# A change to a kernel

A Trainium2 kernel in raw Bass for eight cores. Each change is traced through the code before it is run; then its result is given, and at the end why.

## The reference

~~~python
import jax, jax.numpy as jnp
from jax import lax
import numpy as np
D_MODEL = 1024
BATCH = 4
SEQ = 4096
DEPTH = 1
N_HEADS_A = 8
HEAD_DIM_A = 64
V_DIM_A = 2 * HEAD_DIM_A
QK_WIDTH_A = N_HEADS_A * 2 * HEAD_DIM_A
WIDTH_A = N_HEADS_A * V_DIM_A
Q_BLOCK = 128
CHUNK = 128
N_GROUPS_B = 8
GROUP_DIM_B = 128
WIDTH_B = N_GROUPS_B * GROUP_DIM_B
SECTION_SIZES = (QK_WIDTH_A, QK_WIDTH_A, WIDTH_A, WIDTH_A, WIDTH_B, WIDTH_B, WIDTH_B, D_MODEL, D_MODEL)
IN_WIDTH = 3 * QK_WIDTH_A + WIDTH_A + 3 * WIDTH_B + 2 * D_MODEL
EPS = 1e-6
SUBLN_EPS = 1e-5
NEG_INF = -1e30
def rms_norm(x, g, eps=EPS):
    xf = x.astype(jnp.float32)
    y = xf * lax.rsqrt(jnp.mean(xf * xf, axis=-1, keepdims=True) + eps)
    return (y * g.astype(jnp.float32)).astype(x.dtype)
def layer_norm(x, g, b, eps=EPS):
    xf = x.astype(jnp.float32)
    mu = jnp.mean(xf, axis=-1, keepdims=True)
    var = jnp.mean(jnp.square(xf - mu), axis=-1, keepdims=True)
    y = (xf - mu) * lax.rsqrt(var + eps)
    return (y * g.astype(jnp.float32) + b.astype(jnp.float32)).astype(x.dtype)
def alibi_slopes(n_heads):
    return 2.0 ** (-8.0 * jnp.arange(1, n_heads + 1, dtype=jnp.float32) / n_heads)
def diff_attention(q, k, v, lam, slopes):
    B, S, H, _, dh = q.shape
    nb = S // Q_BLOCK
    scale = HEAD_DIM_A ** -0.5
    q_blocks = q.reshape(B, nb, Q_BLOCK, H, 2, dh).transpose(1, 0, 2, 3, 4, 5)
    k_pos = jnp.arange(S)
    def one_block(args):
        qi, i = args
        q_pos = i * Q_BLOCK + jnp.arange(Q_BLOCK)
        dist_i = q_pos[:, None] - k_pos[None, :]
        causal = dist_i >= 0
        s = jnp.einsum('bqhmd,bkhmd->bhmqk', qi, k,
                       preferred_element_type=jnp.float32) * scale
        s = s - slopes[None, :, None, None, None] * dist_i.astype(jnp.float32)
        s = jnp.where(causal, s, NEG_INF)
        p = jax.nn.softmax(s, axis=-1)
        a = p[:, :, 0] - lam * p[:, :, 1]
        return jnp.einsum('bhqk,bkhe->bqhe', a.astype(v.dtype), v)
    o = lax.map(one_block, (q_blocks, jnp.arange(nb)))
    return o.transpose(1, 0, 2, 3, 4).reshape(B, S, H, v.shape[-1])
def spatial_gating(u, vb, ln_g, ln_b, w_s, b_s):
    B, S, _ = u.shape
    nc = S // CHUNK
    vn = layer_norm(vb, ln_g, ln_b)
    vr = vn.reshape(B, nc, CHUNK, N_GROUPS_B, GROUP_DIM_B)
    tri = jnp.tril(jnp.ones((CHUNK, CHUNK), dtype=w_s.dtype))
    w_causal = w_s * tri[None]
    mixed = jnp.einsum('gts,bcsgd->bctgd', w_causal, vr) + b_s.T[None, None, :, :, None]
    return u * mixed.reshape(B, S, WIDTH_B)
def setup_inputs(seed: int = 0) -> dict:
    key = jax.random.key(seed)
    ks = jax.random.split(key, 20)
    f32 = jnp.float32
    nrm = lambda k, shp, s: jax.random.normal(k, shp, f32) * s
    return {
        "x": jax.random.normal(ks[0], (BATCH, SEQ, D_MODEL), f32),
        "norm_g": 1.0 + nrm(ks[1], (DEPTH, D_MODEL), 0.02),
        "w_in": nrm(ks[2], (DEPTH, D_MODEL, IN_WIDTH), D_MODEL ** -0.5),
        "lam_q1": nrm(ks[3], (DEPTH, HEAD_DIM_A), 0.1),
        "lam_k1": nrm(ks[4], (DEPTH, HEAD_DIM_A), 0.1),
        "lam_q2": nrm(ks[5], (DEPTH, HEAD_DIM_A), 0.1),
        "lam_k2": nrm(ks[6], (DEPTH, HEAD_DIM_A), 0.1),
        "subln_g": 1.0 + nrm(ks[7], (DEPTH, V_DIM_A), 0.02),
        "ln_b_g": 1.0 + nrm(ks[8], (DEPTH, WIDTH_B), 0.02),
        "ln_b_b": nrm(ks[9], (DEPTH, WIDTH_B), 0.02),
        "w_s": nrm(ks[10], (DEPTH, N_GROUPS_B, CHUNK, CHUNK), CHUNK ** -0.5),
        "b_s": 1.0 + nrm(ks[11], (DEPTH, N_GROUPS_B, CHUNK), 0.02),
        "w_a": nrm(ks[12], (DEPTH, WIDTH_A, D_MODEL), WIDTH_A ** -0.5),
        "w_b": nrm(ks[13], (DEPTH, WIDTH_B, D_MODEL), WIDTH_B ** -0.5),
        "w_out": nrm(ks[14], (DEPTH, D_MODEL, D_MODEL), D_MODEL ** -0.5),
        "final_g": 1.0 + nrm(ks[15], (D_MODEL,), 0.02),
    }
def reference(x, norm_g, w_in, lam_q1, lam_k1, lam_q2, lam_k2, subln_g, ln_b_g, ln_b_b,
              w_s, b_s, w_a, w_b, w_out, final_g):
    B, S, D = x.shape
    slopes = alibi_slopes(N_HEADS_A)
    split_idx = [int(i) for i in np.cumsum(SECTION_SIZES)[:-1]]
    for l in range(DEPTH):
        h = rms_norm(x, norm_g[l])
        proj = jnp.einsum('bsd,dc->bsc', h, w_in[l])
        q, k, v, z_a, u, vb, z_b, g_a, g_b = jnp.split(proj, split_idx, axis=-1)
        lam_init = 0.8 - 0.6 * np.exp(-0.3 * l)
        lam = (jnp.exp(jnp.sum(lam_q1[l].astype(jnp.float32) * lam_k1[l].astype(jnp.float32)))
               - jnp.exp(jnp.sum(lam_q2[l].astype(jnp.float32) * lam_k2[l].astype(jnp.float32)))
               + lam_init)
        qh = q.reshape(B, S, N_HEADS_A, 2, HEAD_DIM_A)
        kh = k.reshape(B, S, N_HEADS_A, 2, HEAD_DIM_A)
        vh = v.reshape(B, S, N_HEADS_A, V_DIM_A)
        o = diff_attention(qh, kh, vh, lam, slopes)
        o = rms_norm(o, subln_g[l], SUBLN_EPS) * (1.0 - lam_init)
        y_a = o.reshape(B, S, WIDTH_A) * jax.nn.silu(z_a)
        y_b = spatial_gating(jax.nn.gelu(u), jax.nn.gelu(vb), ln_b_g[l], ln_b_b[l],
                             w_s[l], b_s[l]) * jax.nn.silu(z_b)
        merged = (jax.nn.sigmoid(g_a) * jnp.einsum('bsc,cd->bsd', y_a, w_a[l])
                  + jax.nn.sigmoid(g_b) * jnp.einsum('bsc,cd->bsd', y_b, w_b[l]))
        x = x + jnp.einsum('bsd,de->bse', merged, w_out[l])
    return rms_norm(x, final_g)
~~~

## The kernel

This version passes the check below. Parts that the changes do not touch are left out, as marked.

~~~python
import contextlib
import numpy as np
import ml_dtypes
import concourse.bass as bass
import concourse.mybir as mybir
from concourse.bass_utils import run_bass_kernel_spmd
F32 = mybir.dt.float32
BF16 = mybir.dt.bfloat16
I32 = mybir.dt.int32
AF = mybir.ActivationFunctionType
ALU = mybir.AluOpType
NPBF = ml_dtypes.bfloat16
D = 1024
SEQ = 4096
NB = 32
NOWN = 16
NH = 8
EPS = 1e-6
SUBLN_EPS = 1e-5
LAM_INIT = 0.8 - 0.6 * 1.0
# ... lines 21 to 62 stand in the diff
    def use(key, b):
        table[key] = (b, filled[b])
# ... lines 65 to 91 left out
        for half in range(2):
# ... lines 93 to 102 left out
def build_nc():
    nc = bass.Bass("TRN2", target_bir_lowering=False)
    def din(name, shape, dt=F32):
        return nc.dram_tensor(name, list(shape), dt, kind="ExternalInput").ap()
    x_d = din("x", [SEQ, D])
    w_in_d = din("w_in", [D, 9 * D])
# ... lines 109 to 111 left out
    ng_d = din("norm_g", [D])
    fg_d = din("final_g", [D])
    sgc_d = din("subln_col", [128, 1])
    lng_d = din("ln_b_g", [D])
    lnb_d = din("ln_b_b", [D])
    lam_d = din("lam4", [4 * 64])
# ... lines 118 to 128 stand in the diff
    es1a = contextlib.ExitStack()
    es2 = contextlib.ExitStack()
    def sbuf(stack, name, shape, dt):
        return stack.enter_context(nc.sbuf_tensor("sb_" + name, list(shape), dt))
    def semaphore(name):
        return es.enter_context(nc.semaphore(name))
    with es:
        psall = es.enter_context(nc.psum_tensor("psall", [128, 4096], F32))
        def bank(i):
            return psall[:, i * 512:(i + 1) * 512]
        def tbank(i):
            return bank(i).bitcast(BF16)[:, 0:1024].rearrange("p (c t) -> p c t", c=8)
        hT_own = sbuf(es, "hT_own", [128, 8, NOWN * 128], BF16)
# ... lines 142 to 148 stand in the diff
        neglam = sbuf(es, "neglam", [128, 1], F32)
        ss_all = sbuf(es, "ss_all", [128, NOWN * NH], F32)
        rs_all = sbuf(es, "rs_all", [128, NOWN * NH], F32)
        rs_tmp = sbuf(es, "rs_tmp", [128, NOWN * NH], F32)
        junk = sbuf(es, "junk", [128, 1024], BF16)
        junkp = sbuf(es, "junkp", [128, 128], F32)
        with es1:
            hT_oth = sbuf(es1, "hT_oth", [128, 8, NOWN * 128], BF16)
            with es1a:
                xt = [sbuf(es1a, "xt%d" % i, [128, D], F32) for i in range(NX)]
                xs = [sbuf(es1a, "xs%d" % i, [128, D], BF16) for i in range(2)]
# ... lines 160 to 174 stand in the diff
            B3 = sbuf(es2, "B3", [128, NOWN, D], BF16)
            WB = [sbuf(es2, "wh%d" % i, [128, 8, 512], BF16) for i in range(NWB)]
# ... lines 177 to 182 left out
            tri01 = sbuf(es2, "tri01", [128, 128], F32)
# ... lines 184 to 189 left out
        MT = B3[:].rearrange("p s d -> p (s d)").rearrange("p (c t) -> p c t", c=8)
        s_const = semaphore("s_const")
# ... lines 192 to 199 stand in the diff
        s_xr = [semaphore("s_xr%d" % i) for i in range(2)]
        s_out = [semaphore("s_out%d" % i) for i in range(2)]
        s_sq = semaphore("s_sq")
# ... lines 203 to 207 left out
        s_hta = semaphore("s_hta")
        s_htd = semaphore("s_htd")
# ... lines 210 to 212 left out
        s_vones = semaphore("s_vones")
        s_proj = semaphore("s_proj")
        s_pev = semaphore("s_pev")
# ... lines 216 to 223 stand in the diff
        s_empty = [semaphore("s_empty%d" % i) for i in range(4)]
        s_wsb = semaphore("s_wsb")
        s_vbs = semaphore("s_vbs")
        s_vn = semaphore("s_vn")
        s_mix = semaphore("s_mix")
        s_unit = semaphore("s_unit")
        s_fsq = semaphore("s_fsq")
# ... lines 231 to 240 stand in the diff
                (w_a_d, 0), (w_in_d, C_GA), (w_a_d, 512), (w_in_d, C_GA + 512),
                (w_b_d, 0), (w_in_d, C_GB), (w_b_d, 512), (w_in_d, C_GB + 512),
                (w_out_d, 0), (w_out_d, 512)]
        LAST_OF = [(job, hf, NOWN - 1) for job in ("za", "vb", "u", "zb") for hf in range(2)]
        LAST_OF += [("g", br, half, 3, 3) for br in range(2) for half in range(2)]
        JOB_OF = [0, 1, 2, 3, 4, 5, 6, 7, 8, 8, 9, 9, 10, 10, 11, 11, 12, 12]
# ... lines 247 to 270 stand in the diff
                b, used = USE[("y", 0, half, tg, e4)]
# ... lines 272 to 274 left out
        def ht_done(eng, t):
            if t % 2 == 0:
                eng.wait_ge(s_hta, t // 2 + 1)
            else:
# ... lines 279 to 285 stand in the diff
            e.dma_start(out=gbc[:], in_=ng_d[:].partition_broadcast(128)).then_inc(s_gbc, 16)
            for t in range(NB):
# ... lines 288 to 301 stand in the diff
            e.dma_start(out=tC[1][:].rearrange("p (g t) -> p g t", g=8),
                        in_=wst_d.rearrange("g s t -> s g t")).then_inc(s_c2, 16)
            e.dma_start(out=tri01[:], in_=tri01_d[:, :]).then_inc(s_c2, 16)
# ... lines 305 to 313 left out
        def pool_program():
            e = nc.gpsimd
            e.wait_ge(s_hta, NOWN)
            e.wait_ge(s_htd, NOWN)
# ... lines 318 to 329 stand in the diff
                    b, used = USE[LAST_OF[JOB_OF[n - NWB]]]
                    e.wait_ge(s_full[b], used + 1)
                for ch in range(2):
                    e.dma_start(out=WB[n % NWB][:, :, ch * 256:(ch + 1) * 256],
                                in_=src[:, c0 + ch * 256:c0 + (ch + 1) * 256].rearrange(
                                    "(dc p) c -> p dc c", p=128)).then_inc(s_wh[n % NWB], 16)
# ... lines 336 to 340 left out
        def pe_program():
            e = nc.tensor
            e.wait_ge(s_const, 64)
            for t in range(NB):
                e.wait_ge(s_xs, t + 1)
                if t >= 4:
                    ht_done(e, t - 4)
# ... lines 348 to 427 stand in the diff
                    e.wait_ge(s_empty[b], used)
                for dc in range(8):
                    mm = e.matmul(bank(b), lhsT=hT_own[:, dc, s * 128:(s + 1) * 128], rhs=WB[wi][:, dc, :],
                                  start=(dc == 0), stop=(dc == 7))
                mm.then_inc(s_full[b], 1)
            def transposes(key, src):
                b, used = USE[key]
                e.wait_ge(s_empty[b], used)
                for cc in range(8):
                    mm = e.transpose(tbank(b)[:, cc, :], src[:, cc * 128:(cc + 1) * 128], ident[:])
                mm.then_inc(s_full[b], 1)
            e.wait_ge(s_wsb, 1)
            for g in range(8):
                mm = e.matmul(bank(0)[:, g:g + 1], lhsT=wsb[:, g, :], rhs=onec[:, 0:1], start=True, stop=True)
            mm.then_inc(s_full[0], 1)
# ... lines 443 to 453 left out
            for s in range(NOWN):
                e.wait_ge(s_vn, s + 1)
                for hf in range(2):
                    b, used = USE[("mix", hf, s)]
                    e.wait_ge(s_empty[b], used)
                    for g4 in range(4):
                        g = hf * 4 + g4
                        mm = e.matmul(bank(b)[:, g4 * 128:(g4 + 1) * 128], lhsT=wsb[:, g, :],
# ... lines 462 to 471 left out
            for br in range(2):
                srcT = B2 if br == 0 else B1T
                for half in range(2):
# ... lines 475 to 478 left out
                    for tg in range(4):
# ... lines 480 to 483 left out
                        for e4 in range(4):
# ... lines 485 to 493 left out
                            for dc in range(8):
                                mm = e.matmul(bank(b), lhsT=WB[wg][:, dc, e4 * 128:(e4 + 1) * 128],
# ... lines 496 to 500 left out
            for s in range(NOWN):
                wait_unit(e, 144 + 4 * (s // 4) + 3)
                for hf in range(2):
                    b, used = USE[("out", hf, s)]
                    e.wait_ge(s_empty[b], used)
                    for ec in range(8):
                        mm = e.matmul(bank(b), lhsT=MT[:, ec, s * 128:(s + 1) * 128], rhs=WB[hf][:, ec, :],
                                      start=(ec == 0), stop=(ec == 7))
                    mm.then_inc(s_full[b], 1)
        def act_program():
            e = nc.scalar
            e.wait_ge(s_lamp, 2)
            e.activation(out=lamw[:, 2:4], in_=lamw[:, 0:2], func=AF.Exp).then_inc(s_lame, 1)
            def square(t):
# ... lines 515 to 518 left out
                e.activation(out=junk[:], in_=xt[t % NX][:], func=AF.Square,
                             accum_out=st0[:, c4:c4 + 1]).then_inc(s_sq, 1)
# ... lines 521 to 524 left out
            def evict(t):
                e.wait_ge(s_tp, t + 1)
                ht, lb = hT_blk(t)
                e.activation(out=ht[:, :, lb * 128:(lb + 1) * 128], in_=tbank(t % 4),
                             func=AF.Copy).then_inc(s_hta, 1)
            for i in range(NB + 3):
                if i < NB:
                    square(i)
                if 0 <= i - 1 < NB:
                    root(i - 1)
# ... lines 535 to 551 stand in the diff
                for s in range(NOWN):
# ... lines 553 to 556 left out
                    e.activation(out=tA[a % 2][:], in_=bank(b), func=AF.Silu).then_inc(s_empty[b], 1)
                    a += 1
            for s in range(NOWN):
                b, used = USE[("ya", s)]
                e.wait_ge(s_full[b], used + 1)
                e.activation(out=B2[:, :, s * 128:(s + 1) * 128], in_=tbank(b), func=AF.Copy,
                             scale=sgc[:, 0:1]).then_inc(s_empty[b], 1)
            v = 0
            for hf in range(2):
                for s in range(NOWN):
                    b, used = USE[("vb", hf, s)]
                    c1 = 2 * s + hf
                    e.wait_ge(s_full[b], used + 1)
                    e.activation(out=B1[:, s, hf * 512:(hf + 1) * 512], in_=bank(b), func=AF.Gelu_apprx_tanh,
                                 accum_out=lst[:, c1:c1 + 1]).then_inc(s_empty[b], 1)
# ... lines 572 to 574 left out
                    e.activation(out=junk[:, 0:512], in_=B1[:, s, hf * 512:(hf + 1) * 512], func=AF.Square,
                                 accum_out=lst[:, 32 + c1:32 + c1 + 1]).then_inc(s_vbs, 1)
# ... lines 577 to 609 left out
        def dve_program():
            e = nc.vector
            steps = [0]
            def then_next(ins):
                steps[0] += 1
                ins.then_inc(s_ch, 1)
                e.wait_ge(s_ch, steps[0])
# ... lines 617 to 631 left out
            e.scalar_tensor_tensor(out=junkp[:, 0:64], in0=lamv[:, 128:192], scalar=1.0, in1=lamv[:, 192:256],
                                   op0=ALU.mult, op1=ALU.mult, accum_out=lamw[:, 1:2]).then_inc(s_lamp, 1)
# ... lines 634 to 639 left out
            def mean_square(t):
                c4 = 4 * t
                e.wait_ge(s_sq, t + 1)
                e.tensor_scalar(out=st0[:, c4 + 1:c4 + 2], in0=st0[:, c4:c4 + 1], scalar1=1.0 / D, scalar2=EPS,
                                op0=ALU.mult, op1=ALU.add).then_inc(s_ms, 1)
            def normalize(t):
                c4 = 4 * t
                e.wait_ge(s_rt, t + 1)
                e.reciprocal(out=st0[:, c4 + 3:c4 + 4], in_=st0[:, c4 + 2:c4 + 3]).then_inc(s_rc, 1)
# ... lines 649 to 651 left out
                e.scalar_tensor_tensor(out=xs[t % 2][:], in0=xt[t % NX][:], scalar=st0[:, c4 + 3:c4 + 4], in1=gbc[:],
                                       op0=ALU.mult, op1=ALU.mult).then_inc(s_xs, 1)
            def evict(t):
                e.wait_ge(s_tp, t + 1)
                ht, lb = hT_blk(t)
                e.tensor_copy(out=ht[:, :, lb * 128:(lb + 1) * 128], in_=tbank(t % 4)).then_inc(s_htd, 1)
            for i in range(NB + 3):
                if 0 <= i - 1 < NB:
                    mean_square(i - 1)
                if 0 <= i - 2 < NB:
                    normalize(i - 2)
# ... lines 663 to 721 stand in the diff
            e.memset(onec[:], 1.0).then_inc(s_rs, 1)
            e.wait_ge(s_rs, 1)
            then_next(e.memset(lst[:], 0.0))
            e.wait_ge(s_c2, 80)
            e.tensor_tensor(out=wsb[:], in0=tC[1][:].rearrange("p (g t) -> p g t", g=8),
                            in1=tri01[:, :].unsqueeze(1).to_broadcast([128, 8, 128]), op=ALU.mult).then_inc(s_wsb, 1)
            e.wait_ge(s_full[0], 1)
            e.tensor_copy(out=rwt[:], in_=bank(0)[:, 0:8]).then_inc(s_empty[0], 1)
# ... lines 730 to 736 left out
            for hf in range(2):
                for s in range(NOWN):
# ... lines 739 to 744 left out
                    e.tensor_tensor(out=o_h, in0=tA[a % 2][:], in1=tB[a % 2][:], op=ALU.mult).then_inc(s_unit, 1)
# ... lines 746 to 809 left out
            for s in range(NOWN):
# ... lines 811 to 823 left out
                e.scalar_tensor_tensor(out=xr[:], in0=xr[:], scalar=fst[:, c4 + 3:c4 + 4], in1=lng[:], op0=ALU.mult,
                                       op1=ALU.mult).then_inc(s_fo2, 1)
# ... lines 826 to 831 left out
def _core_order(p):
    own = [2 * s + p for s in range(NOWN)]
    oth = [2 * s + 1 - p for s in range(NOWN)]
    return own, oth
def make_in_maps(x, norm_g, w_in, lam_q1, lam_k1, lam_q2, lam_k2, subln_g, ln_b_g, ln_b_b, w_s, b_s, w_a, w_b, w_out,
# ... lines 837 to 845 left out
    sgc = np.ascontiguousarray(np.asarray(subln_g, f32)[0].reshape(128, 1))
    lng = np.ascontiguousarray(np.asarray(ln_b_g, f32)[0])
    lnb = np.ascontiguousarray(np.asarray(ln_b_b, f32)[0])
    lam4 = np.concatenate([np.asarray(a, f32)[0] for a in (lam_q1, lam_k1, lam_q2, lam_k2)]).astype(f32)
    wst = np.ascontiguousarray(np.asarray(w_s, f32)[0].transpose(0, 2, 1))
# ... lines 851 to 857 stand in the diff
    for c in range(8):
        b, p = c // 2, c % 2
# ... lines 860 to 886 stand in the diff
    out = np.zeros((4, SEQ, D), np.float32)
    for c in range(8):
        b, p = c // 2, c % 2
        own, _ = _core_order(p)
        r = np.asarray(results[c]["out"]).reshape(NOWN, 128, D)
        ov = out[b].reshape(NB, 128, D)
        for s, blk in enumerate(own):
# ... lines 894 to 900 left out
~~~

## The check

Each version is built for the chip and then run in the instruction-level simulator with its race detector on. The run must end, and the outputs must be finite and agree with the reference within bounds. A version can fail by a data race, a semaphore race, a deadlock, NaN or inf, wrong values, a read of memory that it has not written, or a refusal by the build. The simulator fills memory that was never written with NaN and refuses most reads of bytes that still belong to an earlier tile. The race detector takes semaphore waits and drains, with what follows from them, as order. Queue order serves between TensorE's matmuls and transposes, except in the row-tile case below; on another engine it does not order a compute instruction's write after an earlier compute instruction's read, whatever the distance. It also counts as data races, when nothing orders them, two engines on one PSUM bank and 32-partition quadrant, reads included; two matmuls from different row tiles of one tiling mode into one bank and quadrant; and two Pool instructions in which different Q7 cores both read or both write the same 16 partitions, the cores being counted from each operand's start partition. A wait on an engine's compute instruction covers its earlier compute instructions. Most reads of SBUF or PSUM bytes last written under another tensor's name are refused, padding included.

## Change 1, to the kernel above

~~~diff
--- before.py
+++ after.py
@@ -21,42 +21,71 @@
 NEG = -30000.0
 VW = 130
 NX = 5
-NP = 2
+NP = 3
 NWB = 4
 WINDOW = [2, 3, 5, 9, 16, 16, 16, 16]
 C_Q, C_K, C_V, C_ZA, C_U, C_VB, C_ZB, C_GA, C_GB = [i * 1024 for i in range(9)]
 NPROJ = 20
-def head_groups(h):
+HEADS = [7, 6, 5, 4, 3, 2, 1, 0]
+GRAIN = [64, 128, 128, 256, 512, 512, 512, 512]
+NDJ = 16
+NQUANTA = 8 * NPROJ
+def head_steps(h):
     W = WINDOW[h]
-    groups = []
+    steps = []
     for G in range(4):
         s0 = 4 * G
-        steps = []
         for j in range(max(0, s0 - (W - 1)), s0 + 4):
             lo = max(s0, j)
             hi = min(s0 + 3, j + W - 1)
             if hi < lo:
                 continue
             for which in range(2):
-                bi = j if which == 0 else NOWN + j
-                i_d = j - s0 if j >= s0 else -1
-                steps.append((bi, (lo - s0) * 128, (hi - s0 + 1) * 128, i_d, which))
-        groups.append(steps)
-    return groups
-def pulls_of(h):
-    total = sum(len(g) for g in head_groups(h))
-    if h + 1 >= NH:
-        return [0] * total
-    first = 14 if h % 2 == 1 else 0
-    span = max(1, total - 6 - first)
-    out, done = [], 0
-    for t in range(total):
-        want = done
-        if t >= first:
-            want = max(done, min(NPROJ, ((t - first + 1) * NPROJ + span - 1) // span))
-        out.append(want - done)
-        done = want
-    out[-1] += NPROJ - done
+                steps.append((G, j, which, (lo - s0) * 128, (hi - s0 + 1) * 128, j - s0 if j >= s0 else -1))
+    return steps
+def bias_column(h, kind, dj, half=0):
+    if half:
+        return 3 * NDJ * NH + 4 * kind + dj
+    return (h * 3 + kind) * NDJ + dj
+NBIAS = 3 * NDJ * NH + 12
+def segments(h, step):
+    G, j, which, c0, c1, i_d = step
+    g = GRAIN[h]
+    cuts = {c0, c1} | set(range(c0 - c0 % g + g, c1, g))
+    if which and i_d >= 0:
+        cuts |= {min(c0 + 128, c1)}
+    cuts = sorted(cuts)
+    out = []
+    for a, b in zip(cuts, cuts[1:]):
+        half = 1 if b % 128 else 0
+        block = 4 * G + (b - 1) // 128
+        if g > 128:
+            block = 4 * G + -(-b // g) * g // 128 - 1
+        kind = 2 if which and i_d >= 0 and a < c0 + 128 else which
+        out.append((a, b, bias_column(h, kind, block - j, half)))
+    return out
+def quanta_of(p):
+    steps = head_steps(HEADS[p])
+    if p + 1 == NH:
+        return [0] * len(steps)
+    pe = [0.67 * (s[4] - s[3]) / 512 for s in steps]
+    act = [sum(0.18 + 0.00167 * (b - a) for a, b, _ in segments(HEADS[p], s)) for s in steps]
+    want = [act[min(n + 1, len(steps) - 1)] - pe[n] for n in range(len(steps))]
+    low, high = 0.0, 60.0
+    for _ in range(60):
+        level = (low + high) / 2
+        if sum(max(0.0, (level + x) / 0.216) for x in want) < NQUANTA:
+            low = level
+        else:
+            high = level
+    done, owed, out = 0, 0.0, []
+    for x in want:
+        owed += max(0.0, (high + x) / 0.216)
+        n = min(int(owed + 0.5), 8 - done % 8)
+        done = min(NQUANTA, done + n)
+        owed -= n
+        out.append(done)
+    out[-1] = NQUANTA
     return out
 def psum_uses():
     table, filled = {}, [0] * 4
@@ -118,11 +147,9 @@
     wst_d = din("w_sT", [8, 128, 128])
     bst_d = din("b_sT", [128, 8])
     ident_d = din("ident", [128, 128], BF16)
-    tri_d = din("trimask", [128, 128], BF16)
-    om_d = din("omask", [128, 128], BF16)
+    tri_d = din("tri01b", [128, 128], BF16)
+    bias_d = din("bias", [128, NBIAS])
     tri01_d = din("tri01", [128, 128])
-    kaug_d = din("kaug", [NH, 4, SEQ], BF16)
-    qaug_d = din("qaug", [NH, 4, NOWN * 128], BF16)
     out_d = nc.dram_tensor("out", [NOWN * 128, D], F32, kind="ExternalOutput").ap()
     es = contextlib.ExitStack()
     es1 = contextlib.ExitStack()
@@ -142,7 +169,7 @@
         o_n = sbuf(es, "o_n", [128, NOWN, D], BF16)
         ident = sbuf(es, "ident", [128, 128], BF16)
         trim = sbuf(es, "trim", [128, 128], BF16)
-        omask = sbuf(es, "omask", [128, 128], BF16)
+        bias = sbuf(es, "bias", [128, NBIAS], F32)
         sgc = sbuf(es, "sgc", [128, 1], F32)
         lamv = sbuf(es, "lamv", [128, 4 * 64], F32)
         lamw = sbuf(es, "lamw", [128, 8], F32)
@@ -160,15 +187,15 @@
                 st0 = sbuf(es1a, "st0", [128, 4 * NB], F32)
                 gbc = sbuf(es1a, "gbc", [128, D], F32)
             V = [sbuf(es1, "V%d" % b_, [128, NB, VW], BF16) for b_ in range(2)]
-            KT = [[sbuf(es1, "KT%d_%d" % (b_, m), [128, SEQ], BF16) for m in range(2)] for b_ in range(2)]
-            QT = [[sbuf(es1, "QT%d_%d" % (b_, m), [128, NOWN * 128], BF16) for m in range(2)] for b_ in range(2)]
+            KT = [sbuf(es1, "KT%d" % b_, [128, SEQ], BF16) for b_ in range(2)]
+            QT = [sbuf(es1, "QT%d" % b_, [128, NOWN * 128], BF16) for b_ in range(2)]
             P = [sbuf(es1, "P%d" % i, [128, 2, 512], BF16) for i in range(NP)]
-            wQ = sbuf(es1, "wQ", [128, 8, 256], BF16)
-            wK = sbuf(es1, "wK", [128, 8, 256], BF16)
-            wV = sbuf(es1, "wV", [128, 8, 256], BF16)
-            fo = [sbuf(es1, "fo%d" % i, [128, 2, VW], F32) for i in range(2)]
-            fin = [sbuf(es1, "fin%d" % i, [128, 128], F32) for i in range(2)]
-            rl = [sbuf(es1, "rl%d" % i, [128, 4], F32) for i in range(2)]
+            wQ = [sbuf(es1, "wQ%d" % i, [128, 8, 256], BF16) for i in range(2)]
+            wK = [sbuf(es1, "wK%d" % i, [128, 8, 256], BF16) for i in range(2)]
+            wV = [sbuf(es1, "wV%d" % i, [128, 8, 256], BF16) for i in range(2)]
+            fo = [sbuf(es1, "fo%d" % i, [128, 8, VW], F32) for i in range(2)]
+            fin = [sbuf(es1, "fin%d" % i, [128, 4, 128], F32) for i in range(2)]
+            rl = sbuf(es1, "rl", [128, 12], F32)
         with es2:
             B1 = o_n
             B2 = sbuf(es2, "B2", [128, 8, NOWN * 128], BF16)
@@ -192,8 +219,7 @@
         s_lamv = semaphore("s_lamv")
         s_gbc = semaphore("s_gbc")
         s_x = [semaphore("s_x%d" % i) for i in range(NX)]
-        s_aug = [semaphore("s_aug%d" % i) for i in range(2)]
-        s_wqkv = [semaphore("s_w%s" % c) for c in "kqv"]
+        s_wqkv = [[semaphore("s_w%s%d" % (c, i)) for c in "kqv"] for i in range(2)]
         s_wh = [semaphore("s_wh%d" % i) for i in range(NWB)]
         s_c2 = semaphore("s_c2")
         s_fg = semaphore("s_fg")
@@ -216,8 +242,8 @@
         s_qk = semaphore("s_qk")
         s_exp = semaphore("s_exp")
         s_pv = semaphore("s_pv")
-        s_oz = semaphore("s_oz")
-        s_fo = semaphore("s_fo")
+        s_mask = semaphore("s_mask")
+        s_oc = [semaphore("s_oc%d" % i) for i in range(3)]
         s_ch = semaphore("s_ch")
         s_rs = semaphore("s_rs")
         s_full = [semaphore("s_full%d" % i) for i in range(4)]
@@ -231,10 +257,20 @@
         s_fms = semaphore("s_fms")
         s_frt = semaphore("s_frt")
         s_fo2 = semaphore("s_fo2")
-        GROUPS = [head_groups(h) for h in range(NH)]
-        NSTEP = [sum(len(g) for g in GROUPS[h]) for h in range(NH)]
-        FIRST = [sum(NSTEP[:h]) for h in range(NH + 1)]
-        PULLS = [pulls_of(h) for h in range(NH)]
+        STEPS = [(p, st) for p in range(NH) for st in head_steps(HEADS[p])]
+        DONE = [d for p in range(NH) for d in quanta_of(p)]
+        FIRST = [sum(1 for p, _ in STEPS if p < q) for q in range(NH + 1)]
+        NSTEPS = len(STEPS)
+        MASKED = [sum(1 for _, s in STEPS[:n] if s[5] >= 0 and not s[2]) for n in range(NSTEPS + 1)]
+        def group_of(n):
+            return 4 * STEPS[n][0] + STEPS[n][1][0]
+        LAST_IN, FIRST_IN = {}, {}
+        for n, (p, (G, j, which, c0, c1, i_d)) in enumerate(STEPS):
+            for i in range(c0 // 128, c1 // 128):
+                for m in range(2):
+                    ob = (2 * i + m) // 3
+                    LAST_IN[4 * p + G, ob] = n
+                    FIRST_IN.setdefault((4 * p + G, ob), n)
         USE = psum_uses()
         WSRC = [(w_in_d, C_ZA), (w_in_d, C_ZA + 512), (w_in_d, C_VB), (w_in_d, C_VB + 512),
                 (w_in_d, C_U), (w_in_d, C_U + 512), (w_in_d, C_ZB), (w_in_d, C_ZB + 512),
@@ -247,24 +283,12 @@
         def hT_blk(bi):
             return (hT_own, bi) if bi < NOWN else (hT_oth, bi - NOWN)
         def oreg(i, m):
-            if i < 3:
-                bk, off = 4 + i, m * VW
-            else:
-                bk, off = 4 + m, 2 * VW
-            return psall[:, bk * 512 + off:bk * 512 + off + VW], bk
-        def unit_bank(h, u):
-            return [7, 0, 1, 2, 3][u % 5] if h == 0 else 7
-        def unit_before(h, u):
-            if h == 0:
-                return max(0, u - 4)
-            return NPROJ * h + u
-        def last_step_of(steps, i):
-            return max(t for t, st in enumerate(steps) if st[1] <= i * 128 < st[2])
-        def finals(steps, t):
-            c0, c1 = steps[t][1], steps[t][2]
-            return [i for i in range(c0 // 128, c1 // 128) if last_step_of(steps, i) == t]
-        def finals_until(h, G):
-            return h * NOWN + 4 * G
+            r = 2 * i + m
+            return psall[:, (4 + r // 3) * 512 + (r % 3) * VW:(4 + r // 3) * 512 + (r % 3 + 1) * VW], r // 3
+        def unit_bank(p, u):
+            return [7, 0, 1, 2, 3][u % 5] if p == 0 else 7
+        def unit_before(p, u):
+            return max(0, u - 4) if p == 0 else NPROJ * p + u
         def wait_unit(eng, a):
             if 96 <= a < 128:
                 half, tg, e4 = (a - 96) // 16, (a - 96) // 4 % 4, a % 4
@@ -279,7 +303,7 @@
                 eng.wait_ge(s_htd, t // 2 + 1)
         def sp_program():
             e = nc.sync
-            for t_, d_ in ((ident, ident_d), (trim, tri_d), (omask, om_d)):
+            for t_, d_ in ((ident, ident_d), (trim, tri_d), (bias, bias_d)):
                 e.dma_start(out=t_[:], in_=d_[:, :]).then_inc(s_const, 16)
             e.dma_start(out=sgc[:], in_=sgc_d[:, :]).then_inc(s_const, 16)
             e.dma_start(out=lamv[:], in_=lam_d[:].partition_broadcast(128)).then_inc(s_lamv, 16)
@@ -288,14 +312,6 @@
                 if t >= NX:
                     e.wait_ge(s_xs, t - NX + 1)
                 e.dma_start(out=xt[t % NX][:], in_=x_d[t * 128:(t + 1) * 128, :]).then_inc(s_x[t % NX], 16)
-            e.wait_ge(s_hta, NOWN)
-            e.wait_ge(s_htd, NOWN)
-            for h in range(NH):
-                if h >= 2:
-                    e.wait_ge(s_qk, FIRST[h - 1])
-                for m in range(2):
-                    e.dma_start(out=KT[h % 2][m][64:68, :], in_=kaug_d[h]).then_inc(s_aug[h % 2], 16)
-                    e.dma_start(out=QT[h % 2][m][64:68, :], in_=qaug_d[h]).then_inc(s_aug[h % 2], 16)
             e.wait_ge(s_rs, 1)
             e.dma_start(out=lng[:], in_=lng_d[:].partition_broadcast(128)).then_inc(s_c2, 16)
             e.dma_start(out=tC[0][:], in_=lnb_d[:].partition_broadcast(128)).then_inc(s_c2, 16)
@@ -318,12 +334,22 @@
             for b_ in range(2):
                 e.memset(V[b_][:, :, 128:129], 1.0).then_inc(s_vones, 1)
                 e.memset(V[b_][:, :, 129:130], 0.0).then_inc(s_vones, 1)
-            for hp in range(NH // 2):
-                if hp:
-                    e.wait_ge(s_proj, NPROJ * 2 * hp)
-                for wt, c0, s_w in ((wK, C_K, s_wqkv[0]), (wQ, C_Q, s_wqkv[1]), (wV, C_V, s_wqkv[2])):
-                    e.dma_start(out=wt[:], in_=w_in_d[:, c0 + hp * 256:c0 + (hp + 1) * 256].rearrange(
-                        "(dc p) c -> p dc c", p=128)).then_inc(s_w, 16)
+            def pair_weights(pp):
+                hp = HEADS[2 * pp] // 2
+                for wt, c0, s_w in ((wK, C_K, 0), (wQ, C_Q, 1), (wV, C_V, 2)):
+                    e.dma_start(out=wt[pp % 2][:], in_=w_in_d[:, c0 + hp * 256:c0 + (hp + 1) * 256].rearrange(
+                        "(dc p) c -> p dc c", p=128)).then_inc(s_wqkv[pp % 2][s_w], 16)
+            pair_weights(0)
+            pair_weights(1)
+            for n, (p, (G, j, which, c0, c1, i_d)) in enumerate(STEPS):
+                if n == FIRST[p] and p in (2, 4):
+                    e.wait_ge(s_proj, NPROJ * p)
+                    pair_weights(p // 2 + 1)
+                if i_d >= 0 and not which:
+                    e.wait_ge(s_exp, n + 1)
+                    blk = P[n % NP][:, :, c0:c0 + 128]
+                    e.tensor_tensor(out=blk, in0=blk, in1=trim[:, :].unsqueeze(1).to_broadcast([128, 2, 128]),
+                                    op=ALU.mult).then_inc(s_mask, 1)
             e.wait_ge(s_rs, 1)
             for n, (src, c0) in enumerate(WSRC):
                 if n >= NWB:
@@ -348,80 +374,83 @@
                 for dc in range(8):
                     mm = e.transpose(tbank(t % 4)[:, dc, :], xs[t % 2][:, dc * 128:(dc + 1) * 128], ident[:])
                 mm.then_inc(s_tp, 1)
-            def proj_unit(h, u):
-                hh = h % 2
-                b = unit_bank(h, u)
-                n_ev = unit_before(h, u)
-                if n_ev:
-                    e.wait_ge(s_pev, n_ev)
-                if h == 0 and u == 0:
-                    e.wait_ge(s_hta, NOWN)
-                    e.wait_ge(s_htd, NOWN)
-                if hh == 0 and u in (0, 8, 12):
-                    e.wait_ge(s_wqkv[{0: 0, 8: 1, 12: 2}[u]], 16 * (h // 2 + 1))
+            def quantum(p, k):
+                u, q = divmod(k, 8)
+                w0 = HEADS[p] % 2 * 128
+                wi = p // 2 % 2
+                b = unit_bank(p, u)
+                if q == 0:
+                    if unit_before(p, u):
+                        e.wait_ge(s_pev, unit_before(p, u))
+                    if p == 0 and u == 0:
+                        e.wait_ge(s_hta, NOWN)
+                        e.wait_ge(s_htd, NOWN)
+                    if p % 2 == 0 and u in (0, 8, 12):
+                        e.wait_ge(s_wqkv[wi][{0: 0, 8: 1, 12: 2}[u]], 16 * (p // 4 + 1))
                 if u < 12:
-                    wt = wK if u < 8 else wQ
+                    wt = wK[wi] if u < 8 else wQ[wi]
                     tg = u if u < 8 else u - 8
                     ht = hT_own if tg < 4 else hT_oth
                     lo = (tg % 4) * 512
-                    for dc in range(8):
-                        mm = e.matmul(bank(b), lhsT=wt[:, dc, hh * 128:(hh + 1) * 128], rhs=ht[:, dc, lo:lo + 512],
-                                      start=(dc == 0), stop=(dc == 7))
+                    mm = e.matmul(bank(b), lhsT=wt[:, q, w0:w0 + 128], rhs=ht[:, q, lo:lo + 512],
+                                  start=(q == 0), stop=(q == 7))
                 else:
-                    for b4 in range(4):
-                        ht, lb = hT_blk((u - 12) * 4 + b4)
-                        for dc in range(8):
-                            mm = e.matmul(bank(b)[:, b4 * 128:(b4 + 1) * 128],
-                                          lhsT=ht[:, dc, lb * 128:(lb + 1) * 128],
-                                          rhs=wV[:, dc, hh * 128:(hh + 1) * 128], start=(dc == 0), stop=(dc == 7))
-                mm.then_inc(s_proj, 1)
-            def qk(h, G, t, n):
-                hb = h % 2
-                bi, c0, c1, i_d, which = GROUPS[h][G][t]
-                sb = n % 2
+                    b4 = q // 2
+                    ht, lb = hT_blk((u - 12) * 4 + b4)
+                    for dc in range(4 * (q % 2), 4 * (q % 2) + 4):
+                        mm = e.matmul(bank(b)[:, b4 * 128:(b4 + 1) * 128], lhsT=ht[:, dc, lb * 128:(lb + 1) * 128],
+                                      rhs=wV[wi][:, dc, w0:w0 + 128], start=(dc == 0), stop=(dc == 7))
+                if q == 7:
+                    mm.then_inc(s_proj, 1)
+            def qk(n):
+                p, (G, j, which, c0, c1, i_d) = STEPS[n]
+                bi = NOWN * which + j
+                if n == FIRST[p]:
+                    e.wait_ge(s_pev, NPROJ * p + 12)
+                if n == 0:
+                    e.wait_ge(s_pev, NPROJ)
                 if n >= 2:
                     e.wait_ge(s_exp, n - 1)
-                S = psall[:, sb * 1024:(sb + 1) * 1024].rearrange("p (m n) -> p m n", m=2)
                 for m in range(2):
-                    mm = e.matmul(S[:, m, c0:c1], lhsT=KT[hb][m][0:68, bi * 128:(bi + 1) * 128],
-                                  rhs=QT[hb][m][0:68, G * 512 + c0:G * 512 + c1], start=True, stop=(i_d < 0))
-                    if i_d >= 0:
-                        mm = e.matmul(S[:, m, c0:c0 + 128], lhsT=ident[:], rhs=(omask if which else trim)[:],
-                                      start=False, stop=True)
+                    S = bank(2 * (n % 2) + m)
+                    mm = e.matmul(S[:, c0:c1], lhsT=KT[p % 2][64 * m:64 * m + 64, bi * 128:(bi + 1) * 128],
+                                  rhs=QT[p % 2][64 * m:64 * m + 64, G * 512 + c0:G * 512 + c1], start=True, stop=True)
                 mm.then_inc(s_qk, 1)
-            def pv(h, G, t, n):
-                bi, c0, c1, i_d, which = GROUPS[h][G][t]
+            def pv(n):
+                p, (G, j, which, c0, c1, i_d) = STEPS[n]
+                bi = NOWN * which + j
+                g = 4 * p + G
+                if n == FIRST[p]:
+                    e.wait_ge(s_pev, NPROJ * (p + 1))
+                    if p == 0:
+                        e.wait_ge(s_vones, 4)
                 e.wait_ge(s_exp, n + 1)
-                if t == 0:
-                    e.wait_ge(s_oz, 4 * h + G + 1)
-                else:
-                    for i in finals(GROUPS[h][G], t - 1):
-                        if i < 2:
-                            e.wait_ge(s_fo, finals_until(h, G) + i + 1)
-                for i in range(c0 // 128, c1 // 128):
+                blocks = list(range(c0 // 128, c1 // 128))
+                if i_d >= 0 and not which:
+                    blocks = blocks[1:] + blocks[:1]
+                for ob in range(3):
+                    if g and FIRST_IN[g, ob] == n:
+                        e.wait_ge(s_oc[ob], g)
+                fresh = [FIRST_IN[g, ob] == n for ob in range(3)]
+                for i in blocks:
+                    if i == i_d and not which:
+                        e.wait_ge(s_mask, MASKED[n] + 1)
                     for m in range(2):
-                        mm = e.matmul(oreg(i, m)[0], lhsT=P[n % NP][:, m, i * 128:(i + 1) * 128],
-                                      rhs=V[h % 2][:, bi, :], start=False, stop=False, skip_group_check=True)
+                        reg, ob = oreg(i, m)
+                        mm = e.matmul(reg, lhsT=P[n % NP][:, m, i * 128:(i + 1) * 128], rhs=V[p % 2][:, bi, :],
+                                      start=fresh[ob], stop=False, skip_group_check=True)
+                        fresh[ob] = False
                 mm.then_inc(s_pv, 1)
-            for u in range(NPROJ):
-                proj_unit(0, u)
-            for h in range(NH):
-                e.wait_ge(s_pev, NPROJ * (h + 1))
-                e.wait_ge(s_aug[h % 2], 64 * (h // 2 + 1))
-                if h == 0:
-                    e.wait_ge(s_vones, 4)
-                n, u = FIRST[h], 0
-                for G in range(4):
-                    nst = len(GROUPS[h][G])
-                    qk(h, G, 0, n)
-                    for t in range(nst):
-                        if t + 1 < nst:
-                            qk(h, G, t + 1, n + 1)
-                        for _ in range(PULLS[h][n - FIRST[h]]):
-                            proj_unit(h + 1, u)
-                            u += 1
-                        pv(h, G, t, n)
-                        n += 1
+            for k in range(NQUANTA):
+                quantum(0, k)
+            qk(0)
+            for n in range(NSTEPS):
+                p = STEPS[n][0]
+                if n + 1 < NSTEPS:
+                    qk(n + 1)
+                for k in range(DONE[n - 1] if n > FIRST[p] else 0, DONE[n]):
+                    quantum(p + 1, k)
+                pv(n)
             def token_major(key, wi, s):
                 b, used = USE[key]
                 if used:
@@ -535,17 +564,15 @@
                 if 0 <= i - 3 < NB and (i - 3) % 2 == 0:
                     evict(i - 3)
             e.wait_ge(s_htd, NOWN)
-            n = 0
-            for h in range(NH):
-                for G in range(4):
-                    for bi, c0, c1, i_d, which in GROUPS[h][G]:
-                        e.wait_ge(s_qk, n + 1)
-                        if n >= NP:
-                            e.wait_ge(s_pv, n - NP + 1)
-                        S = psall[:, (n % 2) * 1024:(n % 2 + 1) * 1024].rearrange("p (m n) -> p m n", m=2)
-                        e.activation(out=P[n % NP][:, :, c0:c1], in_=S[:, :, c0:c1], func=AF.Exp,
-                                     scale=0.125).then_inc(s_exp, 1)
-                        n += 1
+            for n, (p, step) in enumerate(STEPS):
+                e.wait_ge(s_qk, n + 1)
+                if n >= NP:
+                    e.wait_ge(s_pv, n - NP + 1)
+                S = psall[:, (n % 2) * 1024:(n % 2 + 1) * 1024].rearrange("p (m n) -> p m n", m=2)
+                for a, b, col in segments(HEADS[p], step):
+                    ex = e.activation(out=P[n % NP][:, :, a:b], in_=S[:, :, a:b], func=AF.Exp, scale=0.125,
+                                      bias=bias[:, col:col + 1])
+                ex.then_inc(s_exp, 1)
             e.wait_ge(s_rs, 1)
             a = 0
             for hf in range(2):
@@ -663,59 +690,71 @@
                 if 0 <= i - 3 < NB and (i - 3) % 2 == 1:
                     evict(i - 3)
             e.wait_ge(s_hta, NOWN)
-            def proj_evict(h, u):
-                hb = h % 2
-                b = unit_bank(h, u)
-                e.wait_ge(s_proj, NPROJ * h + u + 1)
+            def proj_evict(p, u):
+                b = unit_bank(p, u)
+                e.wait_ge(s_proj, NPROJ * p + u + 1)
                 if u < 12:
                     dst = KT if u < 8 else QT
                     lo = u * 512 if u < 8 else (u - 8) * 512
-                    e.tensor_copy(out=dst[hb][0][0:64, lo:lo + 512], in_=bank(b)[0:64, :])
-                    e.tensor_copy(out=dst[hb][1][0:64, lo:lo + 512], in_=bank(b)[64:128, :]).then_inc(s_pev, 1)
+                    e.tensor_copy(out=dst[p % 2][:, lo:lo + 512], in_=bank(b)).then_inc(s_pev, 1)
                 else:
                     vg = u - 12
-                    e.tensor_copy(out=V[hb][:, vg * 4:(vg + 1) * 4, 0:128],
+                    e.tensor_copy(out=V[p % 2][:, vg * 4:(vg + 1) * 4, 0:128],
                                   in_=bank(b).rearrange("p (b e) -> p b e", b=4)).then_inc(s_pev, 1)
-            nf = [0]
-            def finalize(h, G, i, n):
-                s = 4 * G + i
-                o0, bk0 = oreg(i, 0)
-                o1, bk1 = oreg(i, 1)
-                r_, fo_, f = rl[s % 2], fo[s % 2], fin[s % 2]
+            def out_copy(g, ob, n):
                 e.wait_ge(s_pv, n + 1)
-                if i < 3:
-                    e.tensor_copy(out=fo_[:].rearrange("p m e -> p (m e)"),
-                                  in_=psall[:, bk0 * 512:bk0 * 512 + 2 * VW]).then_inc(s_fo, 1)
-                else:
-                    e.tensor_copy(out=fo_[:, 0, :], in_=o0)
-                    e.tensor_copy(out=fo_[:, 1, :], in_=o1).then_inc(s_fo, 1)
-                nf[0] += 1
-                e.wait_ge(s_fo, nf[0])
-                then_next(e.reciprocal(out=r_[:, 0:2], in_=fo_[:, :, 128]))
-                then_next(e.tensor_tensor(out=r_[:, 2:3], in0=r_[:, 1:2], in1=neglam[:], op=ALU.mult))
-                then_next(e.tensor_scalar(out=f[:], in0=fo_[:, 0, 0:128], scalar1=r_[:, 0:1], scalar2=None, op0=ALU.mult))
-                o_sh = o_n[:, s, h * 128:(h + 1) * 128]
-                then_next(e.scalar_tensor_tensor(out=o_sh, in0=fo_[:, 1, 0:128], scalar=r_[:, 2:3], in1=f[:],
-                                                 op0=ALU.mult, op1=ALU.add))
-                col = s * NH + h
-                then_next(e.scalar_tensor_tensor(out=junkp[:], in0=o_sh, scalar=1.0, in1=o_sh, op0=ALU.mult,
-                                                 op1=ALU.mult, accum_out=ss_all[:, col:col + 1]))
+                k = 2 if ob == 2 else 3
+                e.tensor_copy(out=fo[g % 2][:, 3 * ob:3 * ob + k, :].rearrange("p r e -> p (r e)"),
+                              in_=psall[:, (4 + ob) * 512:(4 + ob) * 512 + k * VW]).then_inc(s_oc[ob], 1)
+            NPIECES = 7
+            def finalize(g, k):
+                h, G = HEADS[g // 4], g % 4
+                maps = fo[g % 2][:].rearrange("p (i m) e -> p i m e", m=2)
+                if k == 0:
+                    for ob in range(3):
+                        e.wait_ge(s_oc[ob], g + 1)
+                    then_next(e.reciprocal(out=rl[:, 0:8], in_=fo[g % 2][:, :, 128]))
+                rr = rl[:, 0:8].rearrange("p (i m) -> p i m", m=2)
+                o_g = o_n[:, 4 * G:4 * G + 4, h * 128:(h + 1) * 128]
+                if k == 1:
+                    then_next(e.tensor_scalar(out=rl[:, 8:12], in0=rr[:, :, 1], scalar1=neglam[:, 0:1], scalar2=None,
+                                              op0=ALU.mult))
+                if k == 2:
+                    e.tensor_tensor(out=fin[0][:], in0=maps[:, :, 0, 0:128],
+                                    in1=rr[:, :, 0:1].to_broadcast([128, 4, 128]), op=ALU.mult)
+                if k == 3:
+                    then_next(e.tensor_tensor(out=fin[1][:], in0=maps[:, :, 1, 0:128],
+                                              in1=rl[:, 8:12].unsqueeze(2).to_broadcast([128, 4, 128]), op=ALU.mult))
+                if k == 4:
+                    then_next(e.tensor_tensor(out=o_g, in0=fin[0][:], in1=fin[1][:], op=ALU.add))
+                if k == 5:
+                    then_next(e.tensor_tensor(out=fin[0][:], in0=o_g, in1=o_g, op=ALU.mult))
+                if k == 6:
+                    ss = ss_all[:].rearrange("p (s h) -> p s h", h=NH)
+                    then_next(e.reduce_sum(out=ss[:, 4 * G:4 * G + 4, h:h + 1], in_=fin[0][:], axis=mybir.AxisListType.X))
             for u in range(NPROJ):
                 proj_evict(0, u)
-            for h in range(NH):
-                n, u = FIRST[h], 0
-                for G in range(4):
-                    if n:
-                        e.wait_ge(s_pv, n)
-                        e.wait_ge(s_fo, nf[0])
-                    e.memset(psall[:, 2048:2048 + 3 * 512], 0.0).then_inc(s_oz, 1)
-                    for t in range(len(GROUPS[h][G])):
-                        for _ in range(PULLS[h][n - FIRST[h]]):
-                            proj_evict(h + 1, u)
-                            u += 1
-                        for i in finals(GROUPS[h][G], t):
-                            finalize(h, G, i, n)
-                        n += 1
+            piece = NPIECES
+            for n in range(NSTEPS):
+                p = STEPS[n][0]
+                g = group_of(n)
+                for u in range(DONE[n - 1] // 8 if n > FIRST[p] else 0, DONE[n] // 8):
+                    if p + 1 < NH:
+                        proj_evict(p + 1, u)
+                for ob in range(3):
+                    if LAST_IN[g, ob] == n:
+                        while piece < NPIECES:
+                            finalize(g - 1, piece)
+                            piece += 1
+                        out_copy(g, ob, n)
+                if piece < NPIECES:
+                    finalize(g - 1, piece)
+                    piece += 1
+                if LAST_IN[g, 2] == n:
+                    piece = 0
+            while piece < NPIECES:
+                finalize(NH * 4 - 1, piece)
+                piece += 1
             then_next(e.tensor_scalar(out=ss_all[:], in0=ss_all[:], scalar1=1.0 / 128, scalar2=SUBLN_EPS, op0=ALU.mult,
                                       op1=ALU.add))
             rsqrt_magic(ss_all[:], rs_all[:], rs_tmp[:])
@@ -851,7 +890,6 @@
     bst = np.ascontiguousarray(np.asarray(b_s, f32)[0].T)
     ident = np.eye(128, dtype=f32).astype(NPBF)
     ki = np.arange(128)
-    trimask = np.where(ki[:, None] <= ki[None, :], 0.0, NEG).astype(f32).astype(NPBF)
     tri01 = (ki[:, None] <= ki[None, :]).astype(f32)
     slopes = 2.0 ** (-(np.arange(NH) + 1.0))
     in_maps = []
@@ -860,27 +898,20 @@
         own, oth = _core_order(p)
         order = own + oth
         xb = np.ascontiguousarray(x[b].reshape(NB, 128, D)[order].reshape(SEQ, D))
-        omask = np.full((128, 128), 0.0 if p == 1 else NEG, f32).astype(NPBF)
-        kaug = np.zeros((NH, 4, SEQ), f32)
-        qaug = np.zeros((NH, 4, NOWN * 128), f32)
-        kblk = np.repeat(np.asarray(order), 128).astype(f32)
-        kin = np.tile(ki, NB).astype(f32)
-        qblk = np.repeat(np.asarray(own), 128).astype(f32)
-        qin = np.tile(ki, NOWN).astype(f32)
+        bias = np.zeros((128, NBIAS), f32)
         for h in range(NH):
-            sl = slopes[h]
-            kaug[h, 0] = 8.0 * sl * kin
-            kaug[h, 1] = 1024.0 * sl * kblk
-            kaug[h, 2] = 1.0
-            kaug[h, 3] = 1.0
-            qaug[h, 0] = 1.0
-            qaug[h, 1] = 1.0
-            qaug[h, 2] = -8.0 * sl * qin
-            qaug[h, 3] = -1024.0 * sl * qblk
+            for kind in range(3):
+                for dj in range(NDJ):
+                    d = 256 * dj + (128 * (2 * p - 1) if kind else 0)
+                    gone = kind == 2 and p == 0
+                    bias[:, bias_column(h, kind, dj)] = NEG if gone else np.minimum(0.0, slopes[h] * (ki - 127.0 - d))
+                    if h == 0 and dj < 4:
+                        bias[:, bias_column(h, kind, dj, 1)] = NEG if gone else np.minimum(
+                            0.0, slopes[h] * (ki - 63.0 - d))
         in_maps.append({
             "x": xb, "w_in": w_in0, "w_a": w_a0, "w_b": w_b0, "w_out": w_out0, "norm_g": ng, "final_g": fg,
             "subln_col": sgc, "ln_b_g": lng, "ln_b_b": lnb, "lam4": lam4, "w_sT": wst, "b_sT": bst, "ident": ident,
-            "trimask": trimask, "omask": omask, "tri01": tri01, "kaug": kaug.astype(NPBF), "qaug": qaug.astype(NPBF),
+            "tri01b": tri01.astype(NPBF), "tri01": tri01, "bias": bias,
         })
     return in_maps
 def assemble(results):
~~~

### Trace

1. Hunks in the diff's order:
 - constants: NP 2→3, HEADS reversed, GRAIN, `head_steps`, `segments`, `bias_column`, `quanta_of` replace groups and pulls.
 - DRAM inputs: `bias` [128,396] and `tri01b` replace the masks, kaug and qaug.
 - SBUF: KT/QT become one 128-partition tile per buffer; wQ/wK/wV doubled; fo [128,8,130], fin [128,4,128], one rl.
 - semaphores: s_aug, s_oz, s_fo go; s_mask, s_oc[3] and paired s_wqkv come.
 - tables STEPS, DONE, FIRST_IN, LAST_IN, MASKED; `oreg` packs three regions per bank into banks 4-6.
 - SP: aug loads removed. Pool: pair weights and mask multiplies. PE: quanta, row-tiled qk, pv with start flags. ACT: segmented exp with bias. DVE: one-copy evict, out_copy, seven-piece finalize. Host: bias table.

2. Space. es1 after: hT_oth 32768, V 16640, KT 16384, QT 8192, P 6144, weights 24576, fo 8320, fin 4096, rl 48: 117168 bytes. Before, KT and QT alone took 49152, against 24576 now; the weights grew by 12288, fo and fin by about 9.3 KB and P by 2 KB. The total is slightly smaller. `bias` adds 1584 bytes while omask leaves.

3. Constants. The four SP loads on s_const (ident, trim, bias, sgc) still give 64, which PE awaits. ACT reads bias only after s_qk and Pool reads trim only after s_exp, so both inherit that order.

4. QK. m=0 uses partitions 0-63 and m=1 uses 64-127: two row tiles. Do they share a bank? `S = bank(2 * (n % 2) + m)`: n=0 uses banks 0 and 1, n=1 banks 2 and 3. Different banks, and a bank later sees the same row tile. The Trainium skill allows row tiles starting at 64. Head-phase 0's full-row projections used banks 0-3; qk(0) waits `s_pev, NPROJ`. Reuse by n+2 waits s_exp ≥ n+1, so exp n has read the bank. After attention the last pv waited for every exp.

5. PV accumulation. The memset is gone; does any region add to stale data? Regions r=2i+m put r=0..2 in bank 4, 3..5 in bank 5, 6..7 in bank 6. `start=fresh[ob]` is true only for the first matmul in that bank per group. It clears the whole bank's bits, as the skill's PSUM page says, so each other region's first write overwrites and later ones add. The reordered blocks do not matter, since the flag goes to whichever matmul comes first.

6. Bank reuse. Before that start, PE waits `s_oc[ob], g`. out_copy(g,ob) waits s_pv ≥ LAST_IN+1. Bank 4 is last touched at j=s0+1, bank 5 at s0+2, bank 6 at s0+3 (the group's last step). After LAST_IN, PE stays off that bank until the next group's wait. Group 0 needs no wait: the printed earlier uses lie in banks 7 and 0-3.

7. P ring. exp n waits s_pv ≥ n-2, so pv(n-3) is done. Could Pool still be masking that slot? pv of a masked step takes block i_d last and first waits s_mask ≥ MASKED[n]+1. Pool's in-place multiply touches exactly c0:c0+128; PE reads the other blocks meanwhile, disjoint bytes. All Pool operands start at partition 0, so each core keeps its own partitions. Successive Pool writes to one slot are ordered through s_mask, s_pv and s_exp.

8. Segmented exp. Only the last segment increments s_exp; a wait on it covers the earlier ACT instructions. The segments tile c0:c1, which qk wrote whole.

9. Bias arithmetic. Is one reference shared by all keys of a query? Grain 512: segment (0,128) gives ceil(128/512)·512//128−1=3, and (128,512) gives 3 too. Grain 256, b=128 gives block 1, as does b=256. Grain 64 uses ref 63 when b%128=64, else 127. So the constant cancels in softmax. Columns reach 383 and 395, inside 396; dj ≤ 15. For p=0 the other-parity diagonal is NEG (kind 2); its next block has d ≥ 128. The clamp at 0 bites only on keys that trim removes, or entries never used. The deepest exponent on a query's own key is about −32 (head 1: −127/4; head 4: −895/32=−28), in range for bf16 and fp32, so the reciprocal stays finite.

10. Quanta and deadlock. qk(n+1) at a head change waits s_pev ≥ 20p+12 and stands before the last step's quanta. Can the 12 units be evicted by then? `level` spreads 160 quanta over at least 44 steps, with at most 8−done%8 per step and carry; the average is 3.6, so backlog remains about a unit and well over 96 are done one step earlier. DVE evicts the finished units in iterations up to n−1, whose waits on PE are on s_proj for those finished units and on s_pv ≤ n. Within one step, DVE evicts before out_copy; a catch-up of several units in the last step would also alternate with PE through s_proj and s_pev.

11. Buffer turnover. proj_evict(p+1) overwrites KT/QT/V last read by p−1. Its s_proj increment stands behind all qk and pv of p−1 on PE, so the wait covers those reads. Weights: at FIRST[2] Pool waits s_proj ≥ 40 and reloads buffer 0, last used by units 0-39; at FIRST[4] it waits 80 for buffer 1, last used by 40-79. PE awaits 16,16,32,32 for p=0,2,4,6 via `16 * (p // 4 + 1)` on buffer p//2%2. Loads are issued a phase before use.

12. Finalize. Piece 2 has no then_next; is its fin[0] read too early? Piece 3 waits on s_ch, which covers piece 2, before piece 4 reads. fin[0] is rewritten by piece 5 after piece 4's wait and by the next group's piece 2 after piece 6's. rl[:,8:12] is read in piece 3, waited. fo[g%2] is rewritten only after finalize(g-2), all flushed. fo's eight rows are all written: 3, 3 and 2, including column 129, since V's columns 128 and 129 are memset and s_vones ≥ 4 is awaited.

13. Removed waits. SP's s_hta/s_htd waits go with the aug loads; SP's next DMA waits s_rs. That comes after DVE's last out_copy (s_pv = all steps) and its waited finalize, so the reuse of es1 by es2 is ordered. Pool's weight DMAs still follow its own s_hta and s_htd waits.

14. Operand shapes. reduce_sum writes ss[:,4G:4G+4,h:h+1], shape [128,4,1], from [128,4,128]; whether the builder wants the trailing 1 is not on the page, but the element counts agree. Broadcast operands follow the form of the tri01 multiply. Pool touches SBUF only. Weight loads casting fp32 to bf16 are issued from Pool, where the skill's DMA page puts casts.

15. Weighing. No fault found. The riskiest new access is pv's start-flag reuse of the packed banks 4-6 against DVE's copies; `e.wait_ge(s_oc[ob], g)` with `fresh[ob]` closes it. Next are the in-place mask, closed by `MASKED[n] + 1`, and builder acceptance of the reduce shape. The forecast is a pass.

Verdict before the run: it passes the check (chance of passing: 84 in 100).

### Result

The version passed the check. It also gave the right result on a Trainium2 chip.

## Why change 1 passed

A near version gave wrong values:

~~~text
output 0 (4, 4096, 1024): relative error 1.125e-01 (under 2e-2 is asked for); farthest at (1, 1250, 750): 3.293100595474243 for 2.0666773319244385
~~~

From that version to this one:

~~~diff
--- before.py
+++ after.py
@@ -44,9 +44,9 @@
                 steps.append((G, j, which, (lo - s0) * 128, (hi - s0 + 1) * 128, j - s0 if j >= s0 else -1))
     return steps
-def bias_column(h, which, dj, half=0):
+def bias_column(h, kind, dj, half=0):
     if half:
-        return 2 * NDJ * NH + 4 * which + dj
-    return (h * 2 + which) * NDJ + dj
-NBIAS = 2 * NDJ * NH + 8
+        return 3 * NDJ * NH + 4 * kind + dj
+    return (h * 3 + kind) * NDJ + dj
+NBIAS = 3 * NDJ * NH + 12
 def segments(h, step):
     G, j, which, c0, c1, i_d = step
@@ -60,7 +60,8 @@
         half = 1 if b % 128 else 0
         block = 4 * G + (b - 1) // 128
-        if g > 128 and not (which and i_d >= 0 and a == c0):
-            block = 4 * G + min(4, -(-b // g) * g // 128) - 1
-        out.append((a, b, bias_column(h, which, block - j, half)))
+        if g > 128:
+            block = 4 * G + -(-b // g) * g // 128 - 1
+        kind = 2 if which and i_d >= 0 and a < c0 + 128 else which
+        out.append((a, b, bias_column(h, kind, block - j, half)))
     return out
 def quanta_of(p):
@@ -900,14 +901,12 @@
         bias = np.zeros((128, NBIAS), f32)
         for h in range(NH):
-            for which in range(2):
+            for kind in range(3):
                 for dj in range(NDJ):
-                    d = 256 * dj + (128 * (2 * p - 1) if which else 0)
-                    bias[:, bias_column(h, which, dj)] = np.minimum(0.0, slopes[h] * (ki - 127.0 - d))
+                    d = 256 * dj + (128 * (2 * p - 1) if kind else 0)
+                    gone = kind == 2 and p == 0
+                    bias[:, bias_column(h, kind, dj)] = NEG if gone else np.minimum(0.0, slopes[h] * (ki - 127.0 - d))
                     if h == 0 and dj < 4:
-                        bias[:, bias_column(h, which, dj, 1)] = np.minimum(0.0, slopes[h] * (ki - 63.0 - d))
-                    if which and dj == 0 and p == 0:
-                        bias[:, bias_column(h, 1, 0)] = NEG
-                        if h == 0:
-                            bias[:, bias_column(h, 1, 0, 1)] = NEG
+                        bias[:, bias_column(h, kind, dj, 1)] = NEG if gone else np.minimum(
+                            0.0, slopes[h] * (ki - 63.0 - d))
         in_maps.append({
             "x": xb, "w_in": w_in0, "w_a": w_a0, "w_b": w_b0, "w_out": w_out0, "norm_g": ng, "final_g": fg,
~~~

The weakest place is the softmax reference. All keys of a query must subtract the same constant, or their weights no longer compare; this follows from the code's exp bias. In heads of grain above 128, `block = 4 * G + -(-b // g) * g // 128 - 1` gives every segment of a grain one reference block, and the other-parity diagonal segment now obeys it too.

The near version exempted that segment with `not (which and i_d >= 0 and a == c0)`, so it took reference block j, dj = 0. For p = 0 that was harmless, since the column held NEG. For p = 1 the block is a visible earlier one, and unless j is the last block of its grain, its keys were weighted against another reference than the rest.

The message fits: row 1250 is block 9, odd, so p = 1; it is s = 4, the first block of G = 1. At grain 512 its references lie 3 blocks, 768 positions, apart: a factor of e^24 at head 4 and e^3 at head 7. The values are finite and wrong.

A shared reference makes the diagonal use dj up to 3, and live kind-1 segments use the columns of dj 1 to 3 too. Hence the third kind: `gone = kind == 2 and p == 0` hides the diagonal without hiding those.

The trace in hindsight. Step 9 decided it: it asked whether one reference is shared by all keys of a query and found block 3 for both (0,128) and (128,512), the very property the near version broke, and it noted NEG on kind 2 for p = 0. Step 15 ranked the reuse of banks 4-6 as riskiest instead. Step 10's "backlog remains about a unit" is an estimate from the average 160/44 = 3.6, not a run of `quanta_of`; the passing run shows no deadlock there. Step 14's doubt about the trailing 1 in the reduce_sum output is settled: the build took it.

To carry over. When an exp bias replaces in-score position terms and segments are grouped under a reference, check on each core parity that every visible key of a query, the split-off diagonal segment included, uses the same reference, and that a masked column is shared with no live segment.
